# A change to a kernel

A Trainium2 kernel in Tile. Each change is traced through the code before it is run; then its result is given, and at the end why.

## The inputs

From the reference program:

~~~python
D_MODEL = 1024
BATCH = 1
SEQ = 1024
DEPTH = 1
DEC_BATCH = 1
DEC_SEQ = 256
PAST_LEN = 128
GDN_HEADS = 4
GDN_DK = 128
GDN_DV = 128
CONV_WIDTH = 5
CONV_PAD = CONV_WIDTH // 2
CHUNK = 64
DIFF_HEADS = 4
DIFF_DQK = 64
DIFF_DV = 2 * DIFF_DQK
ROPE_THETA = 500000.0
ROPE_DIM = DIFF_DQK // 4
Q_BLOCK = 128
D_FF = int(math.ceil(8 * D_MODEL / 3 / 256)) * 256
ALPHA = (2 * DEPTH) ** 0.25
INIT_BETA = (8 * DEPTH) ** -0.25
GDN_CONV_CH = 2 * GDN_HEADS * GDN_DK + GDN_HEADS * GDN_DV
GDN_Z = GDN_HEADS * GDN_DV
GDN_GATES = 4 * GDN_HEADS
DIFF_QK = DIFF_HEADS * 2 * DIFF_DQK
DIFF_VW = DIFF_HEADS * DIFF_DV
IN_COLS = GDN_CONV_CH + GDN_Z + GDN_GATES + 2 * DIFF_QK + DIFF_VW
MIX_WIDTH = GDN_HEADS * GDN_DV + DIFF_HEADS * DIFF_DV
kernel_name = "hymba_gdn_diffattn_deepnorm_encoder"
_first_inputs = setup_inputs
_narrow_inputs = setup_inputs
~~~

The reference program's inputs, by name, type and shape:

~~~text
x_prompt: float32 [1, 1024, 1024]
x_sample: float32 [1, 256, 1024]
w_in: float32 [1, 1024, 3600]
conv_w: float32 [1, 5, 1536]
a_log: float32 [1, 2, 4]
dt_bias: float32 [1, 2, 4]
gdn_norm_g: float32 [1, 128]
lam_qk: float32 [1, 4, 64]
diff_norm_g: float32 [1, 128]
w_out: float32 [1, 1024, 1024]
ln1_g: float32 [1, 1024]
ln1_b: float32 [1, 1024]
w_gate_up: float32 [1, 1024, 5632]
w_down: float32 [1, 2816, 1024]
ln2_g: float32 [1, 1024]
ln2_b: float32 [1, 1024]
~~~

## The kernel

This version passes the check below. Parts that the changes do not touch are left out, as marked.

~~~python
import math
from contextlib import ExitStack, nullcontext
import concourse.bass as bass
import concourse.tile as tile
from concourse import mybir
from concourse._compat import with_exitstack
F32 = mybir.dt.float32
F32R = mybir.dt.float32r
AF = mybir.ActivationFunctionType
ALU = mybir.AluOpType
AX = mybir.AxisListType
PSUM = bass.MemoryType.PSUM
DRAM = bass.MemoryType.DRAM
P = 128
DM = 1024
KT = DM // P
FF = 2816
NFF = FF // P
H = 4
TOK = (256, 1024)
NT = (2, 8)
ALPHA = 2.0 ** 0.25
LAM_INIT = 0.8 - 0.6 * math.exp(-0.3 * 0)
C_Z, C_G, C_DQ, C_DK, C_DV = 1536, 2048, 2064, 2576, 3088
DEEP = 2
AHEAD = 3
ORDER = ((1, 0), (0, None), (1, 1), (1, 2), (1, 3))
# ... lines 28 to 40 left out
def f32(ap):
    return ap.bitcast(F32)
# ... lines 43 to 59 left out
    with k.tc.tile_pool(name="id_tmp", bufs=1) as tp:
# ... lines 61 to 79 left out
    with k.tc.tile_pool(name="ld_small", bufs=1, side="right") as tp:
# ... lines 81 to 84 left out
        ps = k.pg.tile([P, 512], F32, tag="gp", name="cw_ps")
# ... lines 86 to 99 left out
        pr = tp.tile([P, 2, 64], F32, name="lpr")
        lv = lq.rearrange("p (a b c) -> p a b c", a=2, b=2)
        nc.vector.tensor_tensor(out=pr, in0=lv[:, :, 0, :], in1=lv[:, :, 1, :], op=ALU.mult)
        sm = tp.tile([P, 2], F32, name="lsm")
# ... lines 104 to 121 left out
                ps = k.pt.tile([P, 512], F32, tag="tp", name="xps")
# ... lines 123 to 142 left out
    W = []
# ... lines 144 to 154 left out
        for hi, lo, consume in W:
            ps = k.pm.tile([P, 512], F32, tag="mm", name="dps")
# ... lines 157 to 163 left out
    W = []
# ... lines 165 to 173 left out
        hi = wp.tile([P, KT, 272], F32R, tag=f"nhi{part}", name="nhi")
        lo = wp.tile([P, KT, 272], F32R, tag=f"nlo{part}", name="nlo")
# ... lines 176 to 184 left out
        hi, lo, n = W[part]
# ... lines 186 to 189 left out
            ps = k.pm.tile([P, 512], F32, tag="mm", name="nps")
# ... lines 191 to 200 left out
    nc, V, A = k.nc, k.nc.vector, k.nc.scalar
# ... lines 202 to 209 left out
    A.activation(G.beta, xb, AF.Exp, scale=-1.0)
    V.tensor_scalar(out=G.beta, in0=G.beta, scalar1=1.0, scalar2=None, op0=ALU.add)
    V.reciprocal(out=G.beta, in_=G.beta)
    G.nbeta = t("nbeta", ap)
    V.tensor_scalar(out=G.nbeta, in0=G.beta, scalar1=-1.0, scalar2=None, op0=ALU.mult)
    y, a, s, s2, pl = t("gy"), t("ga"), t("gs"), t("gs2"), t("gpl")
    nt = NT[si]
    V.tensor_tensor(out=y.rearrange("p (a b) -> p a b", a=8), in0=xg,
                    in1=k.dtb.unsqueeze(2).to_broadcast([P, 8, nt]), op=ALU.add)
    V.scalar_tensor_tensor(out=a, in0=y, scalar=-1.0, in1=y, op0=ALU.mult, op1=ALU.max)
    A.activation(a, a, AF.Exp, scale=-1.0)
    V.tensor_scalar(out=s, in0=a, scalar1=2.0, scalar2=None, op0=ALU.add)
    V.reciprocal(out=s, in_=s)
    V.tensor_tensor(out=s, in0=s, in1=a, op=ALU.mult)
    V.tensor_tensor(out=s2, in0=s, in1=s, op=ALU.mult)
    V.tensor_scalar(out=pl, in0=s2, scalar1=2.0 / 19, scalar2=2.0 / 17, op0=ALU.mult, op1=ALU.add)
    for d in (15, 13, 11, 9, 7, 5, 3, 1):
        V.tensor_tensor(out=pl, in0=pl, in1=s2, op=ALU.mult)
        V.tensor_scalar(out=pl, in0=pl, scalar1=2.0 / d, scalar2=None, op0=ALU.add)
    V.tensor_tensor(out=pl, in0=pl, in1=s, op=ALU.mult)
    g = t("g")
    V.scalar_tensor_tensor(out=g, in0=y, scalar=0.0, in1=pl, op0=ALU.max, op1=ALU.add)
    gv = g.rearrange("p (a b) -> p a b", a=8)
    V.tensor_tensor(out=gv, in0=gv, in1=k.nea.unsqueeze(2).to_broadcast([P, 8, nt]), op=ALU.mult)
    ps = k.pg.tile([P, 512], F32, tag="gp", name="gcps")
# ... lines 235 to 240 left out
    pt = k.pg.tile([P, 512], F32, tag="gp", name="gcT_ps")
# ... lines 242 to 246 left out
    V.tensor_tensor(out=G.ekd, in0=ps[:, n8:2 * n8], in1=gc, op=ALU.subtract)
    A.activation(G.ekd, G.ekd, AF.Exp)
    V.tensor_tensor(out=G.ekd[:, 0:h8], in0=G.ekd[:, 0:h8], in1=G.nbeta[:, 0:h8], op=ALU.mult)
    A.activation(G.egt, ps[:, n8:2 * n8], AF.Exp)
    A.activation(G.egc, gc, AF.Exp)
    V.tensor_scalar(out=G.negc, in0=G.egc, scalar1=-1.0, scalar2=None, op0=ALU.mult)
    return G
def rsqrt_small(k, x, n, pool, tag):
    nc, V = k.nc, k.nc.vector
# ... lines 256 to 258 left out
    V.scalar_tensor_tensor(out=t, in0=r, scalar=-0.5, in1=r, op0=ALU.mult, op1=ALU.mult)
    V.tensor_tensor(out=t, in0=t, in1=x, op=ALU.mult)
    V.scalar_tensor_tensor(out=r, in0=t, scalar=1.5, in1=r, op0=ALU.add, op1=ALU.mult)
    return r
def conv_silu(k, si, role, vh, pad):
    nc, V = k.nc, k.nc.vector
# ... lines 265 to 271 left out
        V.tensor_scalar(out=out, in0=pad[:, so:so + n], scalar1=k.cw[:, ti:ti + 1], scalar2=None, op0=ALU.mult)
# ... lines 273 to 277 left out
def prep_front(k, si, vh, c3, G, N, flag, room):
    nc, V, A, PO = k.nc, k.nc.vector, k.nc.scalar, k.nc.gpsimd
    gp = k.gp1
    raw = gp.tile([P, 2, 8, P], F32, tag="raw", name="raw")
    ss = gp.tile([P, 2, 8], F32, tag="ss", name="ss")
# ... lines 283 to 285 left out
            ps = k.pt.tile([P, 512], F32, tag="tp", name="nat_ps")
# ... lines 287 to 295 left out
        sq = gp.tile([P, 8, P], F32, tag="kq", name="sq")
        for role in range(2):
            A.activation(sq[:, 4 * role:4 * role + 4], raw[:, role, u0:u0 + 4], AF.Square)
        V.tensor_reduce(out=ss[:, :, u0:u0 + 4], in_=sq.rearrange("p (a b) c -> p a b c", a=2), op=ALU.add, axis=AX.X)
        yield
    flag.done = True
    sf = ss.rearrange("p a b -> p (a b)")
    V.tensor_scalar(out=sf, in0=sf, scalar1=1e-6, scalar2=None, op0=ALU.add)
    rs = rsqrt_small(k, sf, 16, gp, "l2")
    V.tensor_scalar(out=rs[:, 0:8], in0=rs[:, 0:8], scalar1=P ** -0.5, scalar2=None, op0=ALU.mult)
    rv = raw.rearrange("p a b c -> p (a b) c")
    V.tensor_tensor(out=rv, in0=rv, in1=rs.unsqueeze(2).to_broadcast([P, 16, P]), op=ALU.mult)
# ... lines 308 to 314 left out
def prep_group(k, si, vh, g, raw, G, N):
    nc, V, A, PO = k.nc, k.nc.vector, k.nc.scalar, k.nc.gpsimd
    rec = k.S.rec[si][vh][g]
    u0 = 4 * g
    gp = k.gp1
# ... lines 320 to 325 left out
        ps = k.pt.tile([P, 512], F32, tag="tp", name="t_ps")
# ... lines 327 to 335 left out
        PO.affine_select(out=e, in_=src, compare_op=ALU.is_ge, fill=-30000.0 * scale, base=0,
                         pattern=[[0, 4], [sign, P]], channel_multiplier=-sign)
        A.activation(e, e, AF.Exp, scale=scale)
    e_f, e_n = cumulated(0, "e_f"), cumulated(1, "e_n")
    yield
    V.tensor_tensor(out=e_f, in0=e_f, in1=bc(G.gc, 0), op=ALU.subtract)
    decay(e_f, e_f, 1.0, 1)
    PO.tensor_tensor(out=e_f, in0=e_f, in1=bc(G.nbeta, 0), op=ALU.mult)
# ... lines 344 to 346 left out
        ps = k.pg.tile([P, 512], F32, tag="gp", name="kq_ps")
# ... lines 348 to 353 left out
    V.tensor_tensor(out=e_n, in0=e_n, in1=bc(G.gc, 1), op=ALU.subtract)
# ... lines 355 to 358 left out
        V.tensor_tensor(out=N[d][:, u0:u0 + 4, :], in0=KQ[:, :, 0, :], in1=e, op=ALU.mult)
# ... lines 360 to 365 left out
        V.tensor_tensor(out=e, in0=KQ[:, :, 1, :], in1=e, op=ALU.mult)
# ... lines 367 to 370 left out
    PO.tensor_tensor(out=e_n, in0=e_n, in1=bc(G.nbeta, 1), op=ALU.mult)
# ... lines 372 to 375 left out
        PO.tensor_tensor(out=kd, in0=raw[:, 1, u0:u0 + 4], in1=bc(G.ekd, d), op=ALU.mult)
        nc.sync.dma_start(out=rec[:, :, 2 + 6 * d, :], in_=kd)
    yield
def invert_blocks(k, si, vh):
    nc, V, PO = k.nc, k.nc.vector, k.nc.gpsimd
# ... lines 381 to 383 left out
    U, tmp, T, R = k.Ub, k.itmp, k.iT, k.iR
    def prod(n0, n1, n2, i0, i1, o):
        tv = view(tmp, 0, [[n1 * n2, n0], [n2, n1], [1, n2]])
        V.tensor_tensor(out=tv, in0=view(*i0), in1=view(*i1), op=ALU.mult)
        V.tensor_reduce(out=view(*o), in_=tv, op=ALU.add, axis=AX.X)
    yield
    V.tensor_copy(view(U, 1, [[66, 16]]), view(Wb, 1, [[66, 16]]))
    for s in (2, 4):
        M = 16 // s
        for step in range(2):
            src, so = (Wb, s) if step == 0 else (U, 0)
# ... lines 395 to 418 left out
    nc, V, U = k.nc, k.nc.vector, k.Ub
# ... lines 420 to 431 left out
def invert_levels(k, si, vh, N, G):
    nc, V, A, PO = k.nc, k.nc.vector, k.nc.scalar, k.nc.gpsimd
# ... lines 434 to 436 left out
    lo, up = slice(0, 64), slice(64, 128)
# ... lines 438 to 444 left out
    ps = k.pi.tile([P, 512], F32, tag="inv", name="inv_ps")
    for x, y in ((0, 1), (2, 3)):
        for d in range(2):
            U, D = k.UD[d]
# ... lines 449 to 452 left out
    ps = k.pi.tile([P, 512], F32, tag="inv", name="inv_ps")
    out = []
    for d in range(2):
        U, D = k.UD[d]
# ... lines 457 to 466 left out
    for d in range(2):
        U, D = k.UD[d]
        ps = k.pi.tile([P, 512], F32, tag="inv", name="inv_ps")
# ... lines 470 to 472 left out
    ps = k.pi.tile([P, 512], F32, tag="inv", name="inv_ps")
    U, D = k.UD[0]
# ... lines 475 to 480 left out
    PO.tensor_tensor(out=Db, in0=Db, in1=G.nbeta[:, off:off + 8].unsqueeze(2).to_broadcast([P, 8, P]), op=ALU.mult)
    for g in range(2):
        for d, res in ((0, U), (1, Db)):
# ... lines 484 to 486 left out
    for _ in range(n):
# ... lines 488 to 492 left out
def phase_a(k):
    nc, tc = k.nc, k.tc
    with ExitStack() as es:
        pool = lambda name, bufs, **kw: es.enter_context(tc.tile_pool(name=name, bufs=bufs, **kw))
        k.pt = pool("pt", 2, space=PSUM)
# ... lines 498 to 504 left out
        with tc.tile_pool(name="a_tmp", bufs=1) as tp:
            setup_masks(k, tp)
            gates = [tp.tile([P, 16, NT[si]], F32, name=f"gates{si}") for si in range(2)]
            with tc.tile_pool(name="wnat", bufs=1) as wn, tc.tile_pool(name="a_stg", bufs=2) as stg, \
                    tc.tile_pool(name="a_xs", bufs=4) as xs:
                ahead = [load_x(k, xs, 1, c) for c in range(XA)]
                W = load_nat(k, wn)
# ... lines 512 to 541 left out
        def stage_of(line, nxt, sooner=0):
# ... lines 543 to 548 left out
            if line and not line[0][0] and (nxt is None or not nxt):
                _, rest = line.pop(0)
# ... lines 551 to 573 left out
        def stage(dst):
            def put(si, o, n, ps):
                st = k.wp.tile([P, 512], F32, tag="st", name="st")
                nc.scalar.copy(st[:, :n], ps)
                nc.scalar.dma_start(out=dst(si)[:, o:o + n], in_=st[:, :n])
            return put
        def putz(h):
            def put(si, o, n, ps):
                st = k.wp.tile([P, 512], F32, tag="st", name="zst")
                nc.scalar.activation(st[:, :n], ps, AF.Silu)
                nc.scalar.dma_start(out=k.S.zs[si][h][:, o:o + n], in_=st[:, :n])
# ... lines 585 to 593 left out
        for h in range(H):
            c3 = []
            for role in range(3):
                to_scratch = stage(lambda si, role=role, h=h: k.S.qs[role][:, h])
                pad = pads[(3 * h + role) % 2]
                def put(si, o, n, ps):
                    if si == 1:
                        nc.scalar.copy(pad[:, 2 + o:2 + o + n], ps)
                        if o:
                            wait(flag)
                            c3.append(conv_silu(k, 1, role, h, pad))
                    else:
                        to_scratch(si, o, n, ps)
# ... lines 607 to 660 left out
def attn_load(k, a):
    nc, V, A = k.nc, k.nc.vector, k.nc.scalar
    si, h = a.si, a.h
    def rows(t0, m):
        raw = k.ar.tile([P, 1024], F32, tag="araw", name="araw")
        if si == 1:
            src = k.S.dqk[1][t0 + h, 64 * m:64 * m + 64, :]
            nc.sync.dma_start(out=raw, in_=src.unsqueeze(0).to_broadcast([2, 64, 1024]))
        else:
            src = k.S.dqk[0][t0:t0 + H, 64 * m:64 * m + 64, :].rearrange("h p n -> p h n")
# ... lines 671 to 695 left out
    a.ss = k.asm.tile([P, 8], F32, tag="ass", name="ass")
    a.s0 = k.asm.tile([P, 8], F32, tag="as0", name="as0")
def attn_scores(k, a, i, on_v):
# ... lines 699 to 702 left out
    pr = []
    st = k.asm.tile([P, 4], F32, tag="ast", name="ast")
# ... lines 705 to 736 left out
def attn_out(k, a, qp, tt):
# ... lines 738 to 745 left out
    for j in range(2):
        sq = k.asq.tile([P, P], F32, tag="asq", name="asq")
# ... lines 748 to 768 left out
def attn_run(k, gens, advance):
    hs = [attn_new(k, i % 2, *o) for i, o in enumerate(ORDER)]
# ... lines 771 to 789 left out
    ready = [scores(j) for j in range(DEEP)]
    pend = []
    tt = None
    todo = 0.0
    for j, (a, i) in enumerate(tiles):
# ... lines 795 to 802 left out
        if i % 2 == 0:
            tt = k.ab.tile([P, 8, 256], F32, tag="tt", name="tt")
# ... lines 805 to 826 left out
def chain(k, si, hs):
# ... lines 828 to 830 left out
    ch = [(h, d) for h in hs for d in range(2)]
    tag = f"S{hs[0]}"
    S = k.cs.tile([P, 4, P], F32, tag=tag, name="S")
# ... lines 834 to 836 left out
    nxt = [chain_load(k, si, ch, 0, p) for p in range(2)]
    for step in range(nt):
# ... lines 839 to 845 left out
        up = cs[0] < cs[1]
        o4 = acc[:, :, min(cs):max(cs) + 1:max(cs) - min(cs), :]
        at = [2 * (j // 2) + (j % 2 if up else 1 - j % 2) for j in range(4)]
        if step:
            if step < nt - 1:
                S2 = k.cs.tile([P, 4, P], F32, tag=tag, name="S")
# ... lines 852 to 871 left out
        ps = k.pt.tile([P, 512], F32, tag="tp", name="vn_ps")
# ... lines 873 to 875 left out
        A.copy(vn, ps.rearrange("p (a b) -> p a b", a=4))
        if step + 1 < nt:
            nxt[0] = chain_load(k, si, ch, step + 1, 0)
        yield
        if step < nt - 1:
            ps = k.pt.tile([P, 512], F32, tag="tp", name="ds_ps")
            for j in range(4):
                nc.tensor.matmul(j4(ps, j), lhsT=cur[j][5], rhs=vn[:, j, :], start=True, stop=True)
            if step:
                V.tensor_tensor(out=S2, in0=S2, in1=ps.rearrange("p (a b) -> p a b", a=4), op=ALU.subtract)
                S = S2
            else:
                A.activation(S, ps.rearrange("p (a b) -> p a b", a=4), AF.Copy, scale=-1.0)
        ps = k.pt.tile([P, 512], F32, tag="tp", name="at_ps")
# ... lines 890 to 894 left out
        else:
            V.tensor_tensor(out=o4, in0=o4, in1=pv, op=ALU.subtract)
        if step + 1 < nt:
            nxt[1] = chain_load(k, si, ch, step + 1, 1)
        yield
    for h in hs:
        yield from chain_finish(k, si, h, oacc[h])
def chain_finish(k, si, h, o):
    nc, V, A = k.nc, k.nc.vector, k.nc.scalar
    n, nt = TOK[si], NT[si]
    sq = k.cf.tile([P, 1024], F32, tag="csq", name="csq")[:, :n]
    z = k.cf.tile([P, 1024], F32, tag="cz", name="cz")[:, :n]
    nc.sync.dma_start(out=z, in_=k.S.zs[si][h])
    sv = sq.rearrange("p (a b) -> p a b", b=P)
    A.activation(sv, o, AF.Square)
    ss = k.cf.tile([P, 8], F32, tag="css", name="css")[:, :nt]
    V.tensor_reduce(out=ss, in_=sv, op=ALU.add, axis=AX.X)
    V.tensor_scalar(out=ss, in0=ss, scalar1=1.0 / P, scalar2=1e-6, op0=ALU.mult, op1=ALU.add)
    r = rsqrt_small(k, ss, nt, k.cf, "crms")
    k.nc.gpsimd.tensor_tensor(out=o, in0=o, in1=r.unsqueeze(2).to_broadcast([P, nt, P]), op=ALU.mult)
    yield
    for bo, w in blocks(n):
        ps = k.pt.tile([P, 512], F32, tag="tp", name="ot_ps")
# ... lines 918 to 920 left out
        yield
    nc.sync.dma_start(out=k.S.oT[si][h], in_=z)
def phase_b(k, right):
    nc, tc = k.nc, k.tc
    with ExitStack() as es, ExitStack() as ec:
        pool = lambda name, bufs, **kw: es.enter_context(tc.tile_pool(name=name, bufs=bufs, **kw))
        k.pS = pool("b_pS", 2, space=PSUM)
        k.pt = pool("b_pt", 4, space=PSUM)
# ... lines 929 to 937 left out
        rpool = lambda name, bufs: ec.enter_context(tc.tile_pool(name=name, bufs=bufs, side="right"))
        k.cf, k.co, k.ct, k.cs, k.cl = (rpool("b_c" + n, m) for n, m in (("f", 1), ("o", 2), ("t", 2), ("s", 2), ("l", 12)))
        def thread(hs):
            for _ in range(STAG * hs[0] // 2):
                yield
            for si in (1, 0):
                yield from chain(k, si, hs)
        threads = [[thread((0, 1))], [thread((2, 3))]]
        gens = []
        def weights():
            ec.close()
            yield from load_wout(k, right)
        tail = [weights()]
        def advance(i):
            if threads[i]:
                run_all(threads[i])
            elif i == 0 and not threads[1]:
# ... lines 955 to 961 left out
def ln_load(k, g, b, tiles):
    for t, src in zip(tiles, (g, b)):
        k.nc.sync.dma_start(out=t, in_=src[0].partition_broadcast(P))
    return tiles
def layer_norm(k, t, gb, pool, dst, share=False):
    nc, V = k.nc, k.nc.vector
    st = pool.tile([P, 2, 6], F32, tag="lst", name="lst")
    for i in range(2):
        V.bn_stats(out=st[:, i, :], in_=t[:, 512 * i:512 * i + 512])
    mv = pool.tile([P, 2], F32, tag="lmv", name="lmv")
    V.bn_aggr(out=mv, in_=st)
    va = pool.tile([P, 1], F32, tag="lva", name="lva")
    V.tensor_scalar(out=va, in0=mv[:, 1:2], scalar1=1e-5, scalar2=None, op0=ALU.add)
    V.scalar_tensor_tensor(out=t, in0=t, scalar=mv[:, 0:1], in1=gb[0], op0=ALU.subtract, op1=ALU.mult)
    r = rsqrt_small(k, va, 1, pool, "ln")
    if share:
        nc.scalar.activation(t, t, AF.Copy, scale=r)
        parts = ((nc.gpsimd, 0, 512), (V, 512, 1024)) if share == 2 else ((nc.gpsimd, 0, 1024),)
        for e, a, b in parts:
            e.tensor_tensor(out=t[:, a:b], in0=t[:, a:b], in1=gb[1][:, a:b], op=ALU.add)
            nc.sync.dma_start(out=dst[:, a:b], in_=t[:, a:b])
    else:
        for h in (slice(0, 512), slice(512, 1024)):
            V.scalar_tensor_tensor(out=t[:, h], in0=t[:, h], scalar=r, in1=gb[1][:, h], op0=ALU.mult, op1=ALU.add)
            nc.sync.dma_start(out=dst[:, h], in_=t[:, h])
def load_wout(k, right):
    pool = right.enter_context(k.tc.tile_pool(name="wout", bufs=1, side="right"))
    wv = k.w_out[0].rearrange("(k p) f -> p k f", p=P)
    k.woh = pool.tile([P, KT, DM], F32R, name="woh")
    k.wol = pool.tile([P, KT, DM], F32R, name="wol")
    for i in range(KT):
        raw = k.ar.tile([P, DM], F32, tag="araw", name="worw")
        k.nc.sync.dma_start(out=raw, in_=wv[:, i, :])
        k.nc.scalar.copy(k.woh[:, i, :], raw)
        k.nc.vector.tensor_tensor(out=k.wol[:, i, :], in0=raw, in1=f32(k.woh[:, i, :]), op=ALU.subtract)
        yield
def phase_c(k):
    nc, tc, V, A = k.nc, k.tc, k.nc.vector, k.nc.scalar
    with ExitStack() as es:
        pool = lambda name, bufs: es.enter_context(tc.tile_pool(name=name, bufs=bufs, side="right"))
        op, cp = pool("c_o", 2), pool("c_x", 3)
        sm, gp = pool("c_s", 2), pool("c_gb", 1)
        gb = [gp.tile([P, DM], F32, name="ln1_" + n) for n in "gb"]
        def transposes(t, xt):
            lo = (t % 4) * P
            for b in range(2):
                ps = k.pt.tile([P, 512], F32, tag="tp", name="x1_ps")
                for i in range(4):
                    nc.tensor.transpose(ps[:, i * P:(i + 1) * P], xt[:, (4 * b + i) * P:(4 * b + i + 1) * P], k.ident)
                pv = ps.rearrange("p (a b) -> p a b", a=4)
                if t >= 8:
                    h, l = [x[:, 4 * b:4 * b + 4, lo:lo + P] for x in k.xs]
                elif t < 4:
                    h, l = [x[:, :, lo:lo + P] for x in k.B[b, 0]]
                else:
                    A.copy(k.Braw[b][:, :, lo:lo + P], pv)
                    if b == 0:
                        continue
                    h, l = [x[:, :, lo:lo + P] for x in k.B[1, 1]]
                A.copy(h, pv)
                V.tensor_tensor(out=l, in0=pv, in1=f32(h), op=ALU.subtract)
        pend = []
        for t in (8, 9, 0, 1, 2, 3, 4, 5, 6, 7):
# ... lines 1025 to 1027 left out
            xt = cp.tile([P, DM], F32, tag="xt", name="xt")
            nc.sync.dma_start(out=xt, in_=k.x[si][c * P:(c + 1) * P, :])
            if t == 8:
                ln_load(k, k.ln1_g, k.ln1_b, gb)
            if t == 2:
                k.raws = [pair_raw(k, 0), pair_raw(k, 1)]
# ... lines 1034 to 1036 left out
            for o in (0, 512):
                ps = k.pm.tile([P, 512], F32, tag="mm", name="om_ps")
                mm3(nc, ps, lambda i: oh[:, i, :], lambda i: ol[:, i, :],
                    lambda i: k.woh[:, i, o:o + 512], lambda i: k.wol[:, i, o:o + 512], KT)
                V.scalar_tensor_tensor(out=xt[:, o:o + 512], in0=xt[:, o:o + 512], scalar=ALPHA, in1=ps,
                                       op0=ALU.mult, op1=ALU.add)
            layer_norm(k, xt, gb, sm, k.S.x1[t])
            pend.append((t, xt))
            if len(pend) > LAG:
                transposes(*pend.pop(0))
        for p in pend:
            transposes(*p)
def pair_raw(k, u):
    c = (u % 2) * FF + (u // 2) * 2 * P
    raw = k.wr.tile([P, KT, 2 * P], F32, tag="w", name="wraw")
# ... lines 1052 to 1076 stand in the diff
    for j, (a, b, i) in enumerate(seq):
        m = nc.tensor.matmul(ps, lhsT=a(i), rhs=b(i), start=start and j == 0, stop=stop and j == len(seq) - 1,
# ... lines 1079 to 1147 stand in the diff
            for x in (u3, p1, u2):
# ... lines 1149 to 1294 stand in the diff
    nc = tc.nc
    k = Ctx()
    k.nc, k.tc = nc, tc
    k.x = [x_sample[0], x_prompt[0]]
    k.y = [y_sample[0], y_prompt[0]]
    k.w_in, k.conv_w, k.a_log, k.dt_bias, k.gdn_norm_g = w_in, conv_w, a_log, dt_bias, gdn_norm_g
    k.lam_qk, k.diff_norm_g, k.w_out, k.ln1_g, k.ln1_b = lam_qk, diff_norm_g, w_out, ln1_g, ln1_b
    k.w_gate_up, k.w_down, k.ln2_g, k.ln2_b, k.rope_cs = w_gate_up, w_down, ln2_g, ln2_b, rope_cs
    k.padn, k.G, k.x_hl = 0, [None, None], [None, None]
    S = k.S = Ctx()
    dr = ctx.enter_context(tc.tile_pool(name="scratch", bufs=1, space=DRAM))
    for n, sh in (("gc", lambda s: (8 * NT[s], P)), ("dv", lambda s: (NT[s], P, 512)), ("dqk", lambda s: (8, P, TOK[s])), ("zs", lambda s: (H, P, TOK[s])),
                  ("rec", lambda s: (H if s else 1, 2, P, 4, 9, P)), ("nblk", lambda s: (H if s else 1, 2, 8, 4, 32, 32)),
                  ("ublk", lambda s: (H if s else 1, 2, 2, 8, 4, 32, 32)), ("oT", lambda s: (8, P, TOK[s]))):
# ... lines 1309 to 1348 stand in the diff
    ang = (inv[:, None] * np.arange(TOK[1], dtype=np.float32)[None, :]).astype(np.float32)
    return np.stack([np.cos(ang), np.sin(ang)]).astype(np.float32)
_INS = ['x_prompt', 'x_sample', 'w_in', 'conv_w', 'a_log', 'dt_bias', 'gdn_norm_g', 'lam_qk', 'diff_norm_g',
        'w_out', 'ln1_g', 'ln1_b', 'w_gate_up', 'w_down', 'ln2_g', 'ln2_b', 'rope_cs']
_OUTS = [((1, 1024, 1024), 'float32'), ((1, 256, 1024), 'float32')]
def kernel(**inputs):
    import numpy as _np
    import concourse.bacc as _bacc
    import concourse.tile as _tile
    from concourse import mybir as _mybir
    from concourse.bass_utils import run_bass_kernel_spmd as _run
    inputs = dict(inputs, rope_cs=rope_table())
    nc = _bacc.Bacc("TRN2", target_bir_lowering=False, num_devices=1)
    arrays, args = {}, []
    for name in _INS:
        a = _np.ascontiguousarray(inputs[name])
        arrays[f"in_{name}_dram"] = a
        args.append(nc.dram_tensor(f"in_{name}_dram", a.shape, _mybir.dt.from_np(a.dtype), kind="ExternalInput").ap())
    for i, (shape, dtype) in enumerate(_OUTS):
        dt = _mybir.dt.from_np(_np.dtype(dtype))
        args.append(nc.dram_tensor(f"out_{i}_dram", shape, dt, kind="ExternalOutput").ap())
# ... lines 1370 to 1372 left out
    return tuple(r.results[0][f"out_{i}_dram"] for i in range(len(_OUTS)))
~~~

## The check

Each version is built for the chip and then run in the instruction-level simulator with its race detector on. The run must end, and the outputs must be finite and agree with the reference within bounds. A version can fail by a data race, a semaphore race, a deadlock, NaN or inf, wrong values, a read of memory that it has not written, or a refusal by the build. The simulator fills memory that was never written with NaN and refuses most reads of bytes that still belong to an earlier tile. Tile gives a tile its slot at its first write; tiles of one tag take their slots in the order in which the code first writes them, while other ready work may be reordered; a deadlock over slots is found when the kernel is built.

## Change 1, to the kernel above

~~~diff
--- before.py
+++ after.py
@@ -1052,25 +1052,34 @@
     k.nc.sync.dma_start(out=raw, in_=k.w_gate_up[0].rearrange("(k p) f -> p k f", p=P)[:, :, c:c + 2 * P])
     return raw
 def x_sums(k, pool):
-    nc, V, A, PO = k.nc, k.nc.vector, k.nc.scalar, k.nc.gpsimd
+    V, A = k.nc.vector, k.nc.scalar
     T = {}
     for n in (1, 2, 3, 4):
         T[n] = [pool.tile([P, 4, 512], F32R, name=f"T{n}{p}") for p in "hl"]
     B12, B22 = k.Braw
+    t = {}
+    def sub(n, c, a, b, op=ALU.subtract):
+        if (n, c) not in t:
+            t[n, c] = k.post.tile([P, 512], F32, tag="post", name=f"t{n}")
+        V.tensor_tensor(out=t[n, c], in0=a, in1=b, op=op)
+        return t[n, c]
+    def split(n, c):
+        h, l = T[n][0][:, c], T[n][1][:, c]
+        A.copy(h, t[n, c])
+        V.tensor_tensor(out=l, in0=t[n, c], in1=f32(h), op=ALU.subtract)
+    v = lambda x, c: f32(x[:, c])
     for c in range(4):
-        v = lambda x: f32(x[:, c])
-        t1, t2, t3, t4 = [k.post.tile([P, 512], F32, tag="post", name=f"t{n}") for n in (1, 2, 3, 4)]
-        sub = lambda e, o, a, b: e.tensor_tensor(out=o, in0=a, in1=b, op=ALU.subtract)
-        sub(V, t1, B12[:, c], v(k.B[0, 0][0]))
-        sub(V, t1, t1, v(k.B[0, 0][1]))
-        sub(V, t2, B22[:, c], t1)
-        sub(PO, t3, B22[:, c], B12[:, c])
-        sub(V, t4, v(k.B[1, 0][0]), t2)
-        V.tensor_tensor(out=t4, in0=t4, in1=v(k.B[1, 0][1]), op=ALU.add)
-        for n, t, e in ((2, t2, V), (3, t3, PO), (1, t1, V), (4, t4, PO)):
-            h, l = T[n][0][:, c], T[n][1][:, c]
-            A.copy(h, t)
-            e.tensor_tensor(out=l, in0=t, in1=f32(h), op=ALU.subtract)
+        sub(1, c, B12[:, c], v(k.B[0, 0][0], c))
+        sub(1, c, t[1, c], v(k.B[0, 0][1], c))
+        sub(2, c, B22[:, c], t[1, c])
+        split(2, c)
+        split(1, c)
+        sub(4, c, v(k.B[1, 0][0], c), t[2, c])
+        sub(4, c, t[4, c], v(k.B[1, 0][1], c), ALU.add)
+        split(4, c)
+    for c in range(4):
+        sub(3, c, B22[:, c], B12[:, c])
+        split(3, c)
     return T
 def mm7(nc, ps, s, t, n, start, stop=True, again=False):
     seq = [(s[0], t[1], i) for i in range(n)] + [(s[0], t[0], i) for i in range(n)] + [(s[1], t[0], i) for i in range(n)]
@@ -1079,69 +1088,69 @@
                              skip_group_check=again)
     return m
 def sweep_up(k, T, release):
-    nc, tc, V, A, PO = k.nc, k.tc, k.nc.vector, k.nc.scalar, k.nc.gpsimd
+    nc, tc, V, A = k.nc, k.tc, k.nc.vector, k.nc.scalar
     NU = 2 * (NFF // 2)
     part = lambda x, o=0: lambda i: x[:, o + i, :]
-    count = [0]
     def split(src):
         hi = k.sp.tile([P, 4, P], F32R, tag="sp", name="sph")
         lo = k.sp.tile([P, 4, P], F32R, tag="sp", name="spl")
         A.copy(hi, src)
-        count[0] += 1
-        (V if count[0] % 4 == 0 else PO).tensor_tensor(out=lo, in0=src, in1=f32(hi), op=ALU.subtract)
+        V.tensor_tensor(out=lo, in0=src, in1=f32(hi), op=ALU.subtract)
         return part(hi), part(lo)
     def post(name):
         return k.post.tile([P, 512], F32, tag="post", name=name)
+    def tt(o, a, b, op):
+        V.tensor_tensor(out=o, in0=a, in1=b, op=op)
+        return o
+    def tmp(a, b, op):
+        return tt(k.tmp.tile([P, 512], F32, tag="t", name="wsum").rearrange("p (a b) -> p a b", a=4), a, b, op)
     X = {}
     for n, t in (("11", k.B[0, 0]), ("21", k.B[1, 0]), ("22", k.B[1, 1]), ("T1", T[1]), ("T2", T[2]), ("T3", T[3]), ("T4", T[4])):
         X[n] = [part(x) for x in t]
     S = [[part(x, o) for x in k.xs] for o in (0, 4)]
-    gate = None
-    for u in range(NU):
+    gate = {}
+    def unit(u):
         R = k.raws.pop(0)
-        if u + 2 < NU:
-            k.raws.append(pair_raw(k, u + 2))
         A11, A12, A21, A22 = [R[:, 4 * kh:4 * kh + 4, P * f:P * f + P] for f in range(2) for kh in range(2)]
-        def tmp(a, b, op):
-            t = k.tmp.tile([P, 512], F32, tag="t", name="wsum").rearrange("p (a b) -> p a b", a=4)
-            V.tensor_tensor(out=t, in0=a, in1=b, op=op)
-            return t
         px = k.pm.tile([P, 512], F32, tag="mm", name="gx_ps")
-        py = k.pt.tile([P, 512], F32, tag="tp", name="gy_ps")
-        pz = k.pm.tile([P, 512], F32, tag="mm", name="gz_ps")
         pq = k.pt.tile([P, 512], F32, tag="tp", name="gs_ps")
         p1, u2, u3 = post("p1"), post("u2"), post("u3")
-        s1 = tmp(A21, A22, ALU.add)
-        s2 = tmp(s1, A11, ALU.subtract)
         a = split(A11)
         mm7(nc, px, a, X["11"], 4, True)
         A.copy(p1, px)
         mm7(nc, pq[:, 0:256], a, S[0], 4, True, False)
-        a12 = split(A12)
-        if u == 0:
-            done = mm7(nc, pq[:, 0:256], a12, S[1], 4, False)
-        mm7(nc, py, split(s2), X["T2"], 4, True)
-        V.tensor_tensor(out=u2, in0=py, in1=p1, op=ALU.add)
-        mm7(nc, px, a12, X["21"], 4, False, again=True)
-        if u:
-            done = mm7(nc, pq[:, 0:256], a12, S[1], 4, False)
-        s3 = tmp(A11, A21, ALU.subtract)
-        mm7(nc, py, split(s3), X["T3"], 4, False, again=True)
-        V.tensor_tensor(out=u3, in0=py, in1=p1, op=ALU.add)
+        a = split(A12)
+        done = mm7(nc, pq[:, 0:256], a, S[1], 4, False)
+        mm7(nc, px, a, X["21"], 4, False, again=True)
         a = split(A21)
         with tc.issue_after(done.ins):
             mm7(nc, pq[:, 256:512], a, S[0], 4, True, False)
+        a = split(A22)
+        mm7(nc, pq[:, 256:512], a, S[1], 4, False)
+        if u < 2:
+            yield
+            a = split(A22)
+        py = k.pt.tile([P, 512], F32, tag="tp", name="gy_ps")
+        pz = k.pm.tile([P, 512], F32, tag="mm", name="gz_ps")
+        if u + 2 < NU:
+            k.raws.append(pair_raw(k, u + 2))
+        s1 = tmp(A21, A22, ALU.add)
+        s2 = tmp(s1, A11, ALU.subtract)
+        mm7(nc, py, split(s2), X["T2"], 4, True)
+        tt(u2, py, p1, ALU.add)
+        s3 = tmp(A11, A21, ALU.subtract)
+        mm7(nc, py, split(s3), X["T3"], 4, False, again=True)
+        tt(u3, py, p1, ALU.add)
+        mm7(nc, pz, split(s1), X["T1"], 4, True)
+        tt(u3, pz, u3, ALU.add)
+        mm7(nc, py, a, X["T4"], 4, False, again=True)
+        tt(p1, py, p1, ALU.add)
         s4 = tmp(A12, s2, ALU.subtract)
-        mm7(nc, pz, split(s1), X["T1"], 4, True)
-        V.tensor_tensor(out=u3, in0=pz, in1=u3, op=ALU.add)
-        a = split(A22)
-        mm7(nc, py, a, X["T4"], 4, False, again=True)
-        V.tensor_tensor(out=p1, in0=py, in1=p1, op=ALU.add)
+        a = split(s4)
         if u == NU - 1:
             release()
-        mm7(nc, pq[:, 256:512], a, S[1], 4, False)
-        mm7(nc, pz, split(s4), X["22"], 4, False, again=True)
-        V.tensor_tensor(out=u2, in0=pz, in1=u2, op=ALU.add)
+        mm7(nc, pz, a, X["22"], 4, False, again=True)
+        tt(u2, pz, u2, ALU.add)
         if u % 2 == 0:
             c11 = post("sg")
             A.activation(c11, px, AF.Silu)
@@ -1149,146 +1158,152 @@
                 A.activation(x, x, AF.Silu)
             sq = post("sgs")
             A.activation(sq, pq, AF.Silu)
-            gate = (c11, u2, p1, u3, sq)
-            continue
-        c11, c12, c21, c22, sq = gate
-        hd = k.S.h[u // 2]
-        V.tensor_tensor(out=c11, in0=px, in1=c11, op=ALU.mult)
-        nc.sync.dma_start(out=hd[:, 0, 0:512], in_=c11)
-        for g, x, f, o in ((c22, u3, 1, 640), (c21, p1, 1, 0), (c12, u2, 0, 640)):
-            PO.tensor_tensor(out=x, in0=x, in1=g, op=ALU.mult)
-            nc.sync.dma_start(out=hd[:, f, o:o + 512], in_=x)
-        V.tensor_tensor(out=sq, in0=pq, in1=sq, op=ALU.mult)
-        for f in range(2):
-            nc.sync.dma_start(out=hd[:, f].rearrange("p (a b) -> p a b", a=2)[:, :, 512:640],
-                              in_=sq[:, 256 * f:256 * f + 256].rearrange("p (a b) -> p a b", a=2))
-def sweep_down(k, es):
-    nc, tc, V, A, PO = k.nc, k.tc, k.nc.vector, k.nc.scalar, k.nc.gpsimd
+            gate[u] = (c11, u2, p1, u3, sq)
+        else:
+            finish(u // 2, px, pq, (u2, p1, u3), *gate.pop(u - 1))
+    def finish(p, px, pq, up, c11, c12, c21, c22, sq):
+        put = lambda i, x, s: (nc.sync.dma_start(out=k.S.s[p, i - 1][:, 0:512], in_=x),
+                               nc.sync.dma_start(out=k.S.s[p, i - 1][:, 512:640], in_=s))
+        tt(sq, pq, sq, ALU.mult)
+        q = lambda j: sq[:, P * j:P * j + P]
+        h11 = tt(c11, px, c11, ALU.mult)
+        put(1, h11, q(0))
+        h22 = tt(up[2], up[2], c22, ALU.mult)
+        put(4, h22, q(3))
+        h12 = tt(up[1], up[1], c21, ALU.mult)
+        put(2, h12, q(2))
+        h21 = tt(up[0], up[0], c12, ALU.mult)
+        z = post("hss")
+        w = [z[:, P * j:P * j + P] for j in range(4)]
+        s1 = tt(post("hs1"), h21, h22, ALU.add)
+        tt(w[0], q(1), q(3), ALU.add)
+        put(5, s1, w[0])
+        s2 = tt(post("hs2"), s1, h11, ALU.subtract)
+        tt(w[1], w[0], q(0), ALU.subtract)
+        put(6, s2, w[1])
+        s3 = tt(h21, h11, h21, ALU.subtract)
+        tt(w[2], q(0), q(1), ALU.subtract)
+        put(7, s3, w[2])
+        s4 = tt(post("hs4"), h12, s2, ALU.subtract)
+        tt(w[3], q(2), w[1], ALU.subtract)
+        put(3, s4, w[3])
+    def down_sums(p):
+        W = k.wr.tile([P, 2, 2, 512], F32, tag="w", name="wdraw")
+        nc.sync.dma_start(out=W, in_=wd_pair(k, p).rearrange("(t p) (o f) -> p t o f", p=P, o=2))
+        B11, B12, B21, B22 = [W[:, t, o] for t in range(2) for o in range(2)]
+        t1 = tt(B11, B12, B11, ALU.subtract)
+        t3 = tt(B12, B22, B12, ALU.subtract)
+        t2 = tt(B22, B22, t1, ALU.subtract)
+        tt(B21, B21, t2, ALU.subtract)
+        nc.sync.dma_start(out=k.S.t[p], in_=W.rearrange("p t o f -> p (t o f)"))
+    pair = [unit(0), unit(1)]
+    for g in pair:
+        next(g)
+    for g in pair:
+        for _ in g:
+            pass
+    for u in range(2, NU):
+        for _ in unit(u):
+            pass
+        if u % 2 == 0:
+            down_sums(u // 2 - 1)
+            if u == NU - 2:
+                down_sums(u // 2)
+def wd_pair(k, p):
+    return k.w_down[0][2 * P * p:2 * P * (p + 1), :]
+def sweep_down(k, es, left):
+    nc, tc, V, A = k.nc, k.tc, k.nc.vector, k.nc.scalar
     pool = lambda name, bufs, **kw: es.enter_context(tc.tile_pool(name=name, bufs=bufs, **kw))
-    hp, ssp, stp = [pool(n, b, side="right") for n, b in (("e_h", 3), ("e_ss", 8), ("e_st", 5))]
+    rs, ss = pool("e_rs", 5, side="right"), pool("e_ss", 20, side="right")
     NPR = NFF // 2
+    more = []
+    count = [0]
+    order = [(i, z) for i in (1, 6, 7, 5, 4, 2, 3) for z in range(NPR)]
     raws = {}
-    def load(p):
-        H = hp.tile([P, 2, 1280], F32, tag="h", name="hraw")
-        nc.sync.dma_start(out=H, in_=k.S.h[p])
-        W = k.wr.tile([P, 2, DM], F32, tag="w", name="wdraw")
-        nc.sync.dma_start(out=W, in_=k.w_down[0][2 * P * p:2 * P * (p + 1), :].rearrange("(t p) f -> p t f", p=P))
-        raws[p] = (H, W)
-    def splits(a, b, n=[0]):
+    def load(i, z):
+        s = rs.tile([P, 640], F32, tag="rs", name="sraw")
+        nc.sync.dma_start(out=s, in_=k.S.s[z, i - 1])
+        t = k.tmp.tile([P, 512], F32, tag="t", name="traw")
+        j = {5: 0, 7: 1, 4: 2, 6: 3}
+        src = k.S.t[z][:, 512 * j[i]:512 * j[i] + 512] if i in j else \
+            wd_pair(k, z)[P * (i > 1):P * (i > 1) + P, 512 * (i == 3):512 * (i == 3) + 512]
+        nc.sync.dma_start(out=t, in_=src)
+        return s, t
+    def operands(i, z):
         out = []
-        for pl, src, tag in ((ssp, a, "ss"), (k.sp, b, "sp")):
-            w = src.shape[-1]
-            hi, lo = [pl.tile([P, w], F32R, tag=tag, name=f"{tag}{q}") for q in "hl"]
+        n = count[0]
+        count[0] += 1
+        pools = ((more[0][0], "ss") if more and n % 12 >= 10 else (ss, "ss"),
+                 (more[0][1], "tt") if more and n % 12 >= 3 else (k.sp, "sp"))
+        for (pl, tag), src in zip(pools, load(i, z)):
+            hi, lo = [pl.tile([P, src.shape[-1]], F32R, tag=tag, name=f"{tag}{q}") for q in "hl"]
             A.copy(hi, src)
-            n[0] += 1
-            (V if n[0] % 4 == 0 else PO).tensor_tensor(out=lo, in0=src, in1=f32(hi), op=ALU.subtract)
+            V.tensor_tensor(out=lo, in0=src, in1=f32(hi), op=ALU.subtract)
             out.append((hi, lo))
         return out
-    load(0)
-    load(1)
-    yield
-    ap, gp, sm = pool("e_acc", 1), pool("e_gb", 1), pool("e_s", 2)
+    def mm(ps, ops, u, z):
+        (sh, sl), (th, tl) = ops
+        c = slice(u * P, (u + 1) * P)
+        for j, (a, b) in enumerate(((sh, tl), (sh, th), (sl, th))):
+            nc.tensor.matmul(ps, lhsT=a[:, c], rhs=b, start=z == 0 and j == 0, stop=z == NPR - 1 and j == 2)
+    ready = [operands(1, z) for z in range(3)]
+    yield
+    lpool = lambda name, bufs: left.enter_context(tc.tile_pool(name=name, bufs=bufs))
+    more.append((lpool("e_s2", 4), lpool("e_tt", 18)))
+    ap, gp, sm = lpool("e_acc", 1), lpool("e_gb", 1), lpool("e_s", 2)
     YA, YB = [[ap.tile([P, DM], F32, name=f"y{c}{u}") for u in range(5)] for c in "ab"]
-    s1, s2, s3 = [[ap.tile([P, 512], F32, name=f"s{n}{u}") for u in range(5)] for n in (1, 2, 3)]
+    U2, U3 = [[ap.tile([P, 512], F32, name=f"u{n}{u}") for u in range(5)] for n in (2, 3)]
     gb = [gp.tile([P, DM], F32, name="ln2_" + n) for n in "gb"]
     tok = [(u, u + 4) if u < 4 else (8, 9) for u in range(5)]
-    L, R_ = slice(0, 512), slice(512, 1024)
+    L, R = slice(0, 512), slice(512, 1024)
+    bank = lambda: k.pd.tile([P, 512], F32, tag="dn", name="dn_ps")
+    def add(o, a, b):
+        V.tensor_tensor(out=o, in0=a, in1=b, op=ALU.add)
+    def res(y, x):
+        V.scalar_tensor_tensor(out=y, in0=y, scalar=ALPHA, in1=x, op0=ALU.mult, op1=ALU.add)
+    def norm(u, c):
+        t = tok[u][c]
+        layer_norm(k, (YA, YB)[c][u], gb, sm, k.y[1][t * P:(t + 1) * P, :] if t < 8 else k.y[0][(t - 8) * P:(t - 7) * P, :])
+    for i in (1, 6, 7, 5, 4, 2):
+        ps = [bank() for u in range(5)]
+        for z in range(NPR):
+            ops = ready.pop(0) if ready else operands(i, z)
+            for u in range(5):
+                mm(ps[u], ops, u, z)
+        for u in range(5):
+            if i == 1:
+                A.copy(U2[u], ps[u])
+                if u == 0:
+                    for v in range(5):
+                        for c, Y in enumerate((YA, YB)):
+                            nc.sync.dma_start(out=Y[v], in_=k.S.x1[tok[v][c]])
+                res(YA[u][:, L], U2[u])
+            elif i == 6:
+                add(U2[u], ps[u], U2[u])
+            elif i == 7:
+                add(U3[u], ps[u], U2[u])
+                res(YB[u][:, L], U3[u])
+                res(YB[u][:, R], U3[u])
+            elif i == 5:
+                add(YB[u][:, R], ps[u], YB[u][:, R])
+                add(U2[u], ps[u], U2[u])
+                res(YA[u][:, R], U2[u])
+            elif i == 4:
+                add(YB[u][:, L], ps[u], YB[u][:, L])
+            else:
+                add(YA[u][:, L], ps[u], YA[u][:, L])
+        if i == 7:
+            ln_load(k, k.ln2_g, k.ln2_b, gb)
+        if i == 4:
+            for u in range(5):
+                norm(u, 1)
+    ops = [operands(3, z) for z in range(NPR)]
     for u in range(5):
-        nc.sync.dma_start(out=YA[u], in_=k.S.x1[tok[u][0]])
-        nc.sync.dma_start(out=YB[u][:, L], in_=k.S.x1[tok[u][1]][:, L])
-    dst = {1: [s1[u] for u in range(5)], 2: [YA[u][:, L] for u in range(5)], 6: [s2[u] for u in range(5)],
-           5: [YB[u][:, R_] for u in range(5)], 7: [s3[u] for u in range(5)], 3: [YA[u][:, R_] for u in range(5)],
-           4: [YB[u][:, L] for u in range(5)]}
-    groups = [(p, p + 1) for p in range(0, NPR - 1, 2)]
-    for gi, g in enumerate(groups):
-        last = gi == len(groups) - 1
-        chain = [k.pc.tile([P, 512], F32, tag="ch", name="ch_ps") for u in range(5)]
-        blk = []
-        for p in g:
-            H, W = raws.pop(p)
-            blk.append({(0, 1, 1): H[:, 0, 0:640], (0, 1, 2): H[:, 1, 0:640], (0, 2, 1): H[:, 0, 640:], (0, 2, 2): H[:, 1, 640:],
-                        (1, 1, 1): W[:, 0, L], (1, 1, 2): W[:, 0, R_], (1, 2, 1): W[:, 1, L], (1, 2, 2): W[:, 1, R_]})
-        def sums(z, which, a, b, op, e=V):
-            pl, w, tag = ((stp, 640, "st"), (k.tmp, 512, "t"))[which]
-            t = pl.tile([P, w], F32, tag=tag, name="hsum" if which == 0 else "wdsum")
-            e.tensor_tensor(out=t, in0=blk[z][a] if isinstance(a, tuple) else a, in1=blk[z][b] if isinstance(b, tuple) else b, op=op)
-            return t
-        keep = [{}, {}]
-        def operands(i, z):
-            K, b = keep[z], blk[z]
-            if i == 1:
-                return b[0, 1, 1], b[1, 1, 1]
-            if i == 2:
-                return b[0, 1, 2], b[1, 2, 1]
-            if i == 6:
-                K["S1"] = sums(z, 0, (0, 2, 1), (0, 2, 2), ALU.add)
-                K["T1"] = sums(z, 1, (1, 1, 2), (1, 1, 1), ALU.subtract)
-                K["S2"] = sums(z, 0, K["S1"], (0, 1, 1), ALU.subtract)
-                K["T2"] = sums(z, 1, (1, 2, 2), K["T1"], ALU.subtract)
-                return K["S2"], K["T2"]
-            if i == 5:
-                return K["S1"], K["T1"]
-            if i == 7:
-                return sums(z, 0, (0, 1, 1), (0, 2, 1), ALU.subtract), sums(z, 1, (1, 2, 2), (1, 1, 2), ALU.subtract)
-            if i == 3:
-                return sums(z, 0, (0, 1, 2), K["S2"], ALU.subtract), b[1, 2, 2]
-            return b[0, 2, 2], sums(z, 1, (1, 2, 1), K["T2"], ALU.subtract)
-        for i in (1, 2, 6, 5, 7, 3, 4):
-            ops = [splits(*operands(i, z)) for z in range(2)]
-            if i == 7:
-                nxt = [p for p in (g[0] + 2, g[0] + 3) if p < NPR]
-                if nxt:
-                    load(nxt[0])
-            if i == 4 and len(nxt) > 1:
-                load(nxt[1])
-            for u in range(5):
-                ps = chain[u] if i in (1, 6, 7, 4) else k.pr.tile([P, 512], F32, tag="ro", name="ro_ps")
-                c = slice(u * P, (u + 1) * P)
-                first_ = i not in (6, 7, 4)
-                for z, (s, t) in enumerate(ops):
-                    for j, (a, b) in enumerate(((s[0], t[1]), (s[0], t[0]), (s[1], t[0]))):
-                        nc.tensor.matmul(ps, lhsT=a[:, c], rhs=b, start=first_ and z == 0 and j == 0, stop=z == 1 and j == 2, skip_group_check=not first_)
-                d = dst[i][u]
-                if gi == 0 and i in (2, 3, 4):
-                    V.scalar_tensor_tensor(out=d, in0=d, scalar=ALPHA, in1=ps, op0=ALU.mult, op1=ALU.add)
-                elif gi == 0:
-                    A.copy(d, ps)
-                else:
-                    V.tensor_tensor(out=d, in0=ps, in1=d, op=ALU.add)
-                if last:
-                    add = lambda o, a, b, e=PO: e.tensor_tensor(out=o, in0=a, in1=b, op=ALU.add)
-                    if i == 2:
-                        add(d, d, s1[u])
-                    if i == 5:
-                        add(s2[u], s2[u], d)
-                    if i == 7:
-                        q = dst[5][u]
-                        add(q, q, d)
-                        xq = k.tmp.tile([P, 512], F32, tag="t", name="xq")
-                        nc.sync.dma_start(out=xq, in_=k.S.x1[tok[u][1]][:, R_])
-                        V.scalar_tensor_tensor(out=q, in0=xq, scalar=ALPHA, in1=q, op0=ALU.mult, op1=ALU.add)
-                    if i == 3:
-                        add(d, d, s2[u])
-        if gi == 1:
-            ln_load(k, k.ln2_g, k.ln2_b, gb)
-    H, W = raws.pop(NPR - 1)
-    hw = {}
-    for f in range(2):
-        for b in range(2):
-            hw[f, b] = splits(H[:, f, 640 * b:640 * b + 640], W[:, f, 512 * b:512 * b + 512])
-    for u in range(5):
-        for b, Y in ((0, YA[u]), (1, YB[u])):
-            t = tok[u][b]
-            for o in range(2):
-                ps = k.pr.tile([P, 512], F32, tag="ro", name="ro_ps") if (2 * b + o) % 2 else k.pc.tile([P, 512], F32, tag="ch", name="ch_ps")
-                c = slice(u * P, (u + 1) * P)
-                for f in range(2):
-                    s, t_ = hw[f, b][0], hw[f, o][1]
-                    for j, (x, y) in enumerate(((s[0], t_[1]), (s[0], t_[0]), (s[1], t_[0]))):
-                        nc.tensor.matmul(ps, lhsT=x[:, c], rhs=y, start=f == 0 and j == 0, stop=f == 1 and j == 2)
-                V.tensor_tensor(out=Y[:, 512 * o:512 * o + 512], in0=ps, in1=Y[:, 512 * o:512 * o + 512], op=ALU.add)
-            out = k.y[1][t * P:(t + 1) * P, :] if t < 8 else k.y[0][(t - 8) * P:(t - 7) * P, :]
-            layer_norm(k, Y, gb, sm, share=(t < 9) + (t == 8), dst=out)
+        ps = bank()
+        for z in range(NPR):
+            mm(ps, ops[z], u, z)
+        add(YA[u][:, R], ps, YA[u][:, R])
+        norm(u, 0)
 @with_exitstack
 def hymba_layer(ctx, tc, x_prompt, x_sample, w_in, conv_w, a_log, dt_bias, gdn_norm_g, lam_qk, diff_norm_g,
                 w_out, ln1_g, ln1_b, w_gate_up, w_down, ln2_g, ln2_b, rope_cs, y_prompt, y_sample):
@@ -1309,40 +1324,36 @@
         setattr(S, n, [dr.tile(list(sh(s)), F32, name=f"{n}{s}") for s in range(2)])
     S.qs = dr.tile([3, P, H, 256], F32, name="qs")
     S.x1 = dr.tile([10, P, DM], F32, name="x1s")
-    S.h = dr.tile([NFF // 2, P, 2, 1280], F32, name="hs")
+    S.s = dr.tile([NFF // 2, 7, P, 640], F32, name="hs")
+    S.t = dr.tile([NFF // 2, P, 2048], F32, name="ws")
     k.const = ctx.enter_context(tc.tile_pool(name="const", bufs=1))
     setup_ident(k)
     phase_a(k)
-    k.wr = None
-    with ExitStack() as wrs:
+    with ExitStack() as keep, ExitStack() as left:
         with ExitStack() as bs:
             with ExitStack() as right:
                 phase_b(k, right)
-                k.wr = wrs.enter_context(tc.tile_pool(name="d_wr", bufs=4))
+                k.wr = bs.enter_context(tc.tile_pool(name="d_wr", bufs=4))
                 xb = bs.enter_context(tc.tile_pool(name="d_xb", bufs=1))
                 k.xs = [xb.tile([P, KT, 256], F32R, name=f"xs{p}") for p in "hl"]
                 k.B = {ij: [xb.tile([P, 4, 512], F32R, name=f"B{ij[0]}{ij[1]}{p}") for p in "hl"] for ij in ((0, 0), (1, 0), (1, 1))}
                 k.Braw = [k.wr.tile([P, 4, 512], F32, tag="w", name=f"Braw{b}") for b in range(2)]
-                with ExitStack() as pcd:
-                    k.pm = pcd.enter_context(tc.tile_pool(name="cd_pm", bufs=4, space=PSUM))
-                    k.pt = pcd.enter_context(tc.tile_pool(name="cd_pt", bufs=4, space=PSUM))
-                    phase_c(k)
-                    right.close()
-                    k.sp = wrs.enter_context(tc.tile_pool(name="d_sp", bufs=8, side="right"))
-                    k.tmp = wrs.enter_context(tc.tile_pool(name="d_tmp", bufs=5, side="right"))
-                    k.post = bs.enter_context(tc.tile_pool(name="d_post", bufs=10))
-                    xt = ExitStack()
-                    T = x_sums(k, xt.enter_context(tc.tile_pool(name="d_xt", bufs=1, side="right")))
-                    down = sweep_down(k, wrs)
-                    def release():
-                        xt.close()
-                        next(down)
-                    sweep_up(k, T, release)
-            bs.close()
-            k.pc = wrs.enter_context(tc.tile_pool(name="d_pc", bufs=5, space=PSUM))
-            k.pr = wrs.enter_context(tc.tile_pool(name="d_pr", bufs=3, space=PSUM))
-            for _ in down:
-                pass
+                k.pm = bs.enter_context(tc.tile_pool(name="cd_pm", bufs=4, space=PSUM))
+                k.pt = bs.enter_context(tc.tile_pool(name="cd_pt", bufs=4, space=PSUM))
+                phase_c(k)
+            k.sp = keep.enter_context(tc.tile_pool(name="d_sp", bufs=7, side="right"))
+            k.tmp = keep.enter_context(tc.tile_pool(name="d_tmp", bufs=4, side="right"))
+            k.post = bs.enter_context(tc.tile_pool(name="d_post", bufs=11))
+            xt = ExitStack()
+            T = x_sums(k, xt.enter_context(tc.tile_pool(name="d_xt", bufs=1, side="right")))
+            down = sweep_down(k, keep, left)
+            def release():
+                xt.close()
+                next(down)
+            sweep_up(k, T, release)
+        k.pd = left.enter_context(tc.tile_pool(name="d_pd", bufs=8, space=PSUM))
+        for _ in down:
+            pass
 def rope_table():
     import numpy as np
     inv = (np.float32(1.0) / (np.float32(500000.0) ** (np.arange(0, 16, 2, dtype=np.float32) / np.float32(16)))).astype(np.float32)
~~~

### Trace

1. Hunks in order.
- `x_sums`: GpSimd work moves to VectorE. Tiles come one per (n, c) from `k.post` tag "post"; T3 is computed last.
- `sweep_up`: splits go to VectorE, and `unit(u)` becomes a generator. Units 0 and 1 are interleaved. Touches tags "sp", "t", "post", "mm", "tp", "w".
- `finish`: writes seven operands to `S.s[p, i-1]` ([P, 640]) instead of `S.h`.
- `down_sums`: writes T1, T3, T4, T2 to `S.t[p]`.
- `sweep_down`: each of seven products runs over all 11 pairs in 5 PSUM banks. New pools `e_rs`, `e_s2`, `e_tt`, `k.pd`.
- Top level: `S.s` and `S.t` replace `S.h`; pool scopes move; `d_sp` 7, `d_tmp` 4, `d_post` 11.

2. `x_sums`. t1 = B12 − B11h − B11l, t2 = B22 − t1, t4 = B21h − t2 + B21l, t3 = B22 − B12, all as before. `sub` creates a tile only on the first call for (n, c), so the in-place second call has an initialised source. At most three or so of the 11 post slots must be live per c. All four T pairs are filled for c = 0..3 before a matmul needs them, with Tile ordering the reads. Closed.

3. Units 0 and 1, raw tiles. `k.raws` holds pairs 0 and 1, and Braw holds the other two of 4 "w" slots. Both units pop before either appends. Unit 0's second half calls `pair_raw(k, 2)`, which waits for a Braw tile. Its last reader is `sub(3, 3, ...)`, which does not wait for any raw. No cycle. Unit 2 then pops 2, unit 3 pops 3, and the last append is 21 in unit 19.

4. PSUM in a unit. Could `start=True` on `pq[:, 256:512]` clear bits of an open group in the same bank? The Trainium skill says a starting matmul clears the whole bank's bits in the quadrants it writes. The first-half group ends at `done = mm7(nc, pq[:, 0:256], a, S[1], 4, False)`, and `with tc.issue_after(done.ins):` puts the second start behind it. Matmuls complete in program order, so the first half is finished. Closed.
The pair holds px0, px1, pz0, pz1 in 4 "mm" banks and pq0, pq1, py0, py1 in 4 "tp" banks. Exactly enough, and unit 0's are freed before unit 2.

5. Algebra of a unit. py gets s2·T2 (u2 = py + p1), then s3·T3 (u3 = py + p1), then A22·T4 (p1 = py + p1). pz gets s1·T1 (added to u3), then s4·X22 (added to u2). Same terms as the removed code. For u ≥ 2, `a` at the T4 product is still `split(A22)`, since s1, s2 and s3 splits are passed directly. For u < 2, `a = split(A22)` is redone after the yield. Correct.

6. "sp" with 7 slots: A22 holds 2 while s2, s3 and s1 each use 2. If slots rotated strictly, the eighth tile (s1's lo) would need A22's slot, whose last reader, the T4 product, stands after s1's product in the code. Slots are taken from a free pool, however, so it takes one left by s2. No deadlock.

7. "post", 11 slots, first writes: p1(0), p1(1), u2, u3, sg, sgs, u2, u3, then hs1, hss, hs2, hs4. That is 12 names. Before hs1 is written, `h22`, `h12` and `h21` have consumed unit 0's u3, p1 and u2, so three are freed. Live peak is about 9. Closed.

8. `finish` ordering. `gate[u] = (c11, u2, p1, u3, sq)` unpacks to c11, c12, c21, c22; `up` = (u2, p1, u3). h22 = u3·c22, h12 = p1·c21, h21 = u2·c12. The removed layout put p1 at f = 1 with tokens 0:640, which its `(0, 1, 2)` block reads as A12; u2 is A21. Matches.
The sample tail: pq blocks are (f0,t0), (f0,t1), (f1,t0), (f1,t1) = 11, 21, 12, 22. `put(1, h11, q(0))`, `put(2, h12, q(2))`, `put(4, h22, q(3))` agree. w0 = q1+q3, w1 = w0−q0, w2 = q0−q1, w3 = q2−w1 match S1, S2, S3, S4, stored at 5, 6, 7, 3. All seven indices are written. s3 overwrites h21 after s1 has read it.

9. `down_sums`. In-place order: B11 ← B12−B11; B12 ← B22−B12; B22 ← B22−t1; B21 ← B21−t2. Each source is still original where required. The flattened order is T1, T3, T4, T2, and `j = {5: 0, 7: 1, 4: 2, 6: 3}` selects exactly those. For i = 1, 2, 3 the slice of `wd_pair` gives B11, B21, B22. Calls run for u = 2..20 as p = 0..9, and p = 10 at u = 20, so all 11 are filled. W is 2048 floats, same as the other "w" tiles.

10. Release at u = 21. `split(s4)` holds 2 "sp" slots, then `ready = [operands(1, z) for z in range(3)]` asks for 6. The eighth waits for s4's product. That product needs only s4, B22 and pz, none of which waits for the prefetch; no later sweep-up split needs a slot. The three raw loads read `S.s[0..2, 0]`, written by earlier finishes. The X entries for T are last used at T4, before `xt.close()`. No cycle.

11. Space per partition, in bytes. Sweep-up: wr 32768, xs 16384, B 49152, post 22528, sp 14336, tmp 8192, T 65536 = 208896, against the old 210944 (post 20480, sp 16384, tmp 10240). Smaller, so it fits beside the same const pool.
After release, rs 12800 + ss 51200 = 64000, inside T's 65536.
Down: right 86528; left e_s2 10240, e_tt 36864, Y 40960, U 20480, gb 8192 = 116736. Sum 203264 plus small LN tiles, a few hundred bytes, still below the sweep-up total. Fits.

12. Pool nesting. sp and tmp, then xt, open on the right after `right` exits; xt closes before rs and ss open. Left pools close with `bs` before `left` opens e_s2 onward. `pm` and `pt` close before the 8 banks of `k.pd`. Consistent.

13. Operand slots in `sweep_down`. Per 12 calls: ss 10×2 = 20, e_s2 2×2 = 4, sp 3×2 = 6, e_tt 9×2 = 18; all match the buffers. The last list holds 11 sets at once: n = 66..76, so n%12 = 6..11, 0..4. ss needs 18, e_s2 4, sp 6, e_tt 16. All fit, so the held list cannot deadlock.

14. Down products. Each bank starts at z = 0, j = 0 and stops at z = 10, j = 2; five banks interleave without sharing. The next product can use three free banks, then those evacuated.
C11 = αx + M1 + M2; U2 = M1 + M6; U3 = U2 + M7; C21 = αx + U3 + M4; C22 = αx + U3 + M5; C12 = αx + U2 + M5 + M3. These agree with the old T4 sign. x1 loads precede every `res`, and each half gets α once. `norm(u, 1)` follows M5 and M4, and `norm(u, 0)` follows M2 and M3. `ln_load` is at i = 7, before both.

15. Engine rules. Every new VectorE instruction has at most one PSUM input (pq, px, py, pz or ps). GpSimd is removed from the changed lines of this region. The SP loads that read `S.s` stand in the code behind the finishes that write it, with Tile's waits.

16. Weighing: no fault was found. The riskiest access is the prefetch of six "sp" tiles at release while s4 holds two of seven; `mm7(nc, pz, a, X["22"], 4, False, again=True)` frees them without depending on the prefetch. The 11 sets held for product 3 also fit their slots. The forecast is a pass, with slot allocation the remaining risk.

Verdict before the run: it passes the check (chance of passing: 86 in 100).

### Result

The version passed the check. It also gave the right result on a Trainium2 chip.

## Why change 1 passed

A near version deadlocked:

~~~text
DeadlockException: Deadlock detected!
Tile spl_14321 (needed by I-14323, InstTensorTensor from kernel.py::1098) is waiting for a slot of tag 'sp' of pool 'd_sp' (bufs=7); all of that tag's slots are held by sph_14292, sph_14304, sph_14316, sph_14320, spl_14293, spl_14305, spl_14317.
Tile traw_14546 (needed by I-14547, InstDMACopy from kernel.py::1229) is waiting for a slot of tag 't' of pool 'd_tmp' (bufs=4); all of that tag's slots are held by traw_14465, traw_14492, traw_14519, wsum_14275.
[cut]
~~~

From that version to this one:

~~~diff
--- before.py
+++ after.py
@@ -1147,7 +1147,8 @@
         tt(p1, py, p1, ALU.add)
         s4 = tmp(A12, s2, ALU.subtract)
+        a = split(s4)
         if u == NU - 1:
             release()
-        mm7(nc, pz, split(s4), X["22"], 4, False, again=True)
+        mm7(nc, pz, a, X["22"], 4, False, again=True)
         tt(u2, pz, u2, ALU.add)
         if u % 2 == 0:
~~~

The weak point is the hand-over at `u == NU - 1`. `release()` calls `next(down)`, and `ready = [operands(1, z) for z in range(3)]` first-writes six "sp" tiles that only the first down product frees. That product needs `k.pd`, which the code opens only after `bs` has closed `cd_pm` and `cd_pt`, behind every sweep-up matmul.

In the near version `split(s4)` stood after `release()`. Six prefetched tiles plus s4's hi make seven, so s4's lo has no slot. The message shows this: `spl_14321` waits, and the holders are three hi/lo pairs (14292/14293, 14304/14305, 14316/14317), likely the prefetch, plus `sph_14320`, likely s4's hi. The pz matmul lacks its lo, sweep-up cannot end, and the prefetch is never freed. The blocked `traw_14546` is likely a consequence: later operands, and `wsum_14275`, likely s4's own sum.

Here `a = split(s4)` comes first: two plus six is eight, so the last prefetched tile waits only for `mm7(nc, pz, a, X["22"], 4, False, again=True)`, which needs nothing from the prefetch. The deciding rule, first writes of one tag in code order, comes from the stated checker rules; the message confirms the full tag. The near version gave no program.

The trace in hindsight. One detail is false: step 13 says that its per-12 counts all match the buffers, but "sp" has 7 slots against a count of 6; the spare slot does no harm. Step 10 decided it: s4's two tiles come first, six follow, and the eighth waits for a product independent of the prefetch. The count against seven slots holds, and step 16 names the same spot, though it never tries the opposite order. Step 13's slot sums (18, 4, 6, 16) and step 11's totals (208896, 210944, 203264 bytes) recount correctly. Step 11 leaned on the const pool, whose lines are left out, by comparison with the old total. The pass settles the slot-allocation risk left open in step 16; the chip's right result was a separate run.

To carry over. When a prefetch into a shared tag is placed before the end of the phase that must finish first, add the slots the prefetch holds to those the remaining work still has to write. Check that the remaining work's tiles are first-written before the prefetch, or that slots are left for them.
